# A change to a kernel

A Trainium2 kernel in Tile for eight cores. Each change is traced through the code before it is run; then its result is given, and at the end why.

## The inputs

From the reference program:

~~~python
D_MODEL = 1024
BATCH = 1
SEQ = 256
DEPTH = 1
CHUNK = 64
Q_BLOCK = 128
EPS = 1e-6
N_HEADS = 16
N_KV_HEADS = 4
HEAD_DIM = 64
ROPE_DIM = HEAD_DIM // 4
ROPE_THETA = 500000.0
IDX_HEADS = 8
IDX_DIM = 64
TOPK_MAX = 256
SSD_D_INNER = 2 * D_MODEL
SSD_HEAD_DIM = 64
SSD_HEADS = SSD_D_INNER // SSD_HEAD_DIM
SSD_GROUPS = 4
SSD_STATE = 128
SSD_CONV = 4
SSD_XBC = SSD_D_INNER + 2 * SSD_GROUPS * SSD_STATE
N_EXPERT_GROUPS = 4
EXPERTS_PER_GROUP = 8
EXPERT_TOPK = 2
EXPERT_HIDDEN = 256
Q_W = N_HEADS * HEAD_DIM
KV_W = N_KV_HEADS * HEAD_DIM
IQ_W = IDX_HEADS * IDX_DIM
SPLITS = (Q_W, KV_W, KV_W, IQ_W, IDX_DIM, IDX_HEADS, SSD_D_INNER, SSD_XBC, SSD_HEADS, D_MODEL, D_MODEL)
IN_PROJ_W = sum(SPLITS)
kernel_name = "hybrid_dsa_ssd_hiermoe_block"
~~~

The reference program's inputs, by name, type and shape, before any split over the cores:

~~~text
x: bfloat16 [1, 256, 1024]
attn_norm: bfloat16 [1, 1024]
w_in: bfloat16 [1, 1024, 9320]
q_norm: bfloat16 [1, 64]
k_norm: bfloat16 [1, 64]
idx_k_norm: bfloat16 [1, 64]
conv_w: bfloat16 [1, 4, 3072]
conv_b: bfloat16 [1, 3072]
dt_bias: bfloat16 [1, 32]
a_log: bfloat16 [1, 32]
d_skip: bfloat16 [1, 32]
ssd_norm: bfloat16 [1, 2048]
w_attn_branch: bfloat16 [1, 1024, 1024]
w_ssd_branch: bfloat16 [1, 2048, 1024]
w_out: bfloat16 [1, 1024, 1024]
ffn_norm: bfloat16 [1, 1024]
w_route_group: bfloat16 [1, 1024, 4]
b_route_group: bfloat16 [1, 4]
w_route_expert: bfloat16 [1, 1024, 32]
b_route_expert: bfloat16 [1, 32]
w_gate: bfloat16 [1, 4, 8, 1024, 256]
w_up: bfloat16 [1, 4, 8, 1024, 256]
w_down: bfloat16 [1, 4, 8, 256, 1024]
~~~

## The kernel

This version passes the check below. Parts that the changes do not touch are left out, as marked.

~~~python
import numpy as np
import concourse.bass as bass
from concourse import mybir
from concourse.kernels.custom_comms import mesh
F32 = mybir.dt.float32
BF = mybir.dt.bfloat16
ACT = mybir.ActivationFunctionType
ALU = mybir.AluOpType
AX = mybir.AxisListType
G = [list(range(8))]
C8 = ("core_a", "core_b", "hbm")
NEG = -1.0e30
EPS = 1e-6
def input_shard_spec():
    return {
        "w_attn_branch": (None, None, C8),
        "w_ssd_branch": (None, None, C8),
        "w_gate": (None, ("core_a", "core_b"), "hbm", None, None),
        "w_up": (None, ("core_a", "core_b"), "hbm", None, None),
        "w_down": (None, ("core_a", "core_b"), "hbm", None, None),
    }
def _tables():
# ... lines 23 to 36 left out
    ident = np.eye(128)
# ... lines 38 to 58 left out
    adm = np.where((r[None, :] // 64) <= (r[:, None] // 64), 0.0, NEG).astype(np.float32)
    own = np.arange(8)[:, None, None] * 16 + np.arange(2)[None, :, None] * 128 + np.arange(16)[None, None, :]
    own = own.reshape(8, 32)
    cs4 = np.stack([np.tile(cos_[:, own], (1, 1, 4)) for cos_ in (cos2, sin2)], 2)
# ... lines 63 to 70 left out
def kernel(tc, ins, outs):
    nc = tc.nc
    V, S, P, T, Q = nc.vector, nc.scalar, nc.gpsimd, nc.tensor, nc.sync
# ... lines 74 to 85 left out
    with tc.sbuf_pool(name="sb", bufs=1) as sb, tc.sbuf_pool(name="sp_", bufs=12) as sp_, tc.sbuf_pool(name="lp_", bufs=4) as lp_, tc.psum_pool(name="pp", bufs=8) as pp:
        def st(name, shape, dt=F32, tag=None):
            return sb.tile(shape, dt, name=name, tag=tag or name)
        def tm(name, shape, dt=F32):
            n = int(np.prod(shape[1:])) * (4 if dt == F32 else 2)
            assert n <= 2048
            return (lp_ if n > 1024 else sp_).tile(shape, dt, name=name, tag="x")
        def ps(name, dt=F32):
            return pp.tile([128, 512 if dt == F32 else 1024], dt, name=name, tag="b")
# ... lines 95 to 101 left out
        S.dma_start(out=gAb[:], in_=ins["attn_norm"][0].rearrange("(k p) -> p k", p=128))
        S.dma_start(out=tabb[:, 0:128], in_=tabb_d[:, 0:128])
        wi = ins["w_in"][0].rearrange("(k p) n -> p k n", p=128)
        def wload(name, off, n, tag=None):
            w = st(name, [128, 8, n], BF, tag=tag)
            Q.dma_start(out=w[:], in_=wi[:, :, bass.ds(off, n)])
            return w
        gB1 = st("gB1", [128, 3, 64], BF)
        S.dma_start(out=gB1[:, 0, :], in_=ins["idx_k_norm"][:, :].to_broadcast([128, 64]))
# ... lines 111 to 123 left out
        P.dma_start(out=cs4[:].rearrange("p a n -> p (a n)"), in_=cs_d[:, bass.ds(pidp * 512, 512)])
# ... lines 125 to 127 left out
        P.dma_start(out=rw[0:4, 256:512].rearrange("j (a c) -> j a c", a=2), in_=cw[:, 2048:3072].rearrange("j (a c) -> j a c", a=2)[:, :, bass.ds(grpp * 128, 128)])
        P.dma_start(out=rw[4:5, 256:512].rearrange("j (a c) -> j a c", a=2), in_=cb[:, 2048:3072].rearrange("j (a c) -> j a c", a=2)[:, :, bass.ds(grpp * 128, 128)])
        P.dma_start(out=rw[0:4, 0:256], in_=cw[:, bass.ds(pidp * 256, 256)])
        P.dma_start(out=rw[4:5, 0:256], in_=cb[:, bass.ds(pidp * 256, 256)])
        hv = st("hv", [128, 3, 4], BF)
        for j, nm in enumerate(["dt_bias", "a_log", "d_skip"]):
            P.dma_start(out=hv[:, j, :], in_=ins[nm][:, bass.ds(pidp * 4, 4)].to_broadcast([128, 4]))
        adm = st("adm", [32, 256])
        P.dma_start(out=adm[:], in_=adm_d[bass.ds(pidp * 32, 32), :])
        vec = st("vec", [10, 128], BF)
        P.dma_start(out=vec[8:10, :], in_=ins["ssd_norm"][0, bass.ds(pidp * 256, 256)].rearrange("(j p) -> j p", p=128))
        xo = st("xo", [32, 1024], BF, tag="xo")
        P.dma_start(out=xo[:], in_=x.rearrange("(t r) n -> t r n", t=2)[:, bass.ds(pidp * 16, 16), :])
# ... lines 141 to 157 left out
        rb = st("rb", [32, 36], BF)
        Q.dma_start(out=rb[:, 0:4], in_=ins["b_route_group"][:, :].to_broadcast([32, 4]))
        Q.dma_start(out=rb[:, 4:36], in_=ins["b_route_expert"][:, :].to_broadcast([32, 32]))
        wrb = st("wrb", [128, 8, 36], BF)
        Q.dma_start(out=wrb[:, :, 0:4], in_=ins["w_route_group"][0].rearrange("(k p) n -> p k n", p=128))
# ... lines 163 to 173 left out
        o = 0
        def tb(n):
            nonlocal o
            a = tab[:, o:o + n]; o += n
            return a
        ident, perm, c16, s16, u0, sel, mske, msko = [tb(n) for n in (128, 128, 32, 32, 256, 32, 8, 8)]
        tri = u0[:, 0:128]
        identb, neg2 = tabb[:, 0:128], tabb[:, 128:384]
        sel3 = tabb[0:96, 384:896]
        slt = tabb[:, 896:960]
        ones = st("ones", [128, 128])
        V.memset(ones[:], 1.0)
        onesb = st("onesb", [128, 128], BF)
        V.memset(onesb[:], 1.0)
# ... lines 188 to 190 left out
        V.memset(eps[:], EPS)
        def rpow(o_, i_, shape_ap):
            P.tensor_tensor(o_, i_, shape_ap, ALU.pow)
        ET = mybir.EngineType
        def projT(name, lhs):
            p_ = ps(name)
            for k in range(8):
                for hl in range(2):
                    T.matmul(p_[:, 0:256], lhsT=lhs(k), rhs=xhl[:, k, hl, :], start=(k == 0 and hl == 0), stop=(k == 7 and hl == 1))
            return p_
        def projN(p_, t, n, w):
            for k in range(8):
                for hl in range(2):
                    T.matmul(p_[:, 0:n], lhsT=xhl[:, k, hl, t * 128:(t + 1) * 128], rhs=w(k), start=(k == 0 and hl == 0), stop=(k == 7 and hl == 1))
# ... lines 205 to 208 left out
        junk = st("junk", [128, 1024], BF)
        es = st("es", [128, 2])
        ms = st("ms", [128, 2])
        rstd = st("rstd", [128, 2])
        RS = st("RS", [128, 256])
        cc = c16.rearrange("p (t d) -> p t d", t=2)
        sn = s16.rearrange("p (t d) -> p t d", t=2)
        with tc.manual_schedule(engines={ET.PE, ET.Activation, ET.DVE}):
            V.tensor_copy(gA[:], gAb[:])
            for k2 in range(4):
# ... lines 219 to 223 left out
                for kk in range(2):
                    k = 2 * k2 + kk
                    S.activation(xhl[:, k, 0, :], tp[:, kk * 256:(kk + 1) * 256], ACT.Copy, scale=gA[:, k:k + 1])
                for kk in range(2):
                    k = 2 * k2 + kk
# ... lines 229 to 231 left out
            for t in range(2):
                p_ = ps("pi")
                projN(p_, t, 76, lambda k: wA[:, k, 512:588])
                pi.append(p_)
            A1 = st("A1", [128, 2, 76])
            for t in range(2):
                S.activation(junk[:], xt[:, t, :], ACT.Square, accum_out=ss[:, t:t + 1])
                S.activation(A1[:, t, :], pi[t][:, 0:76], ACT.Copy)
            V.tensor_scalar(ms[:], ss[:], 1.0 / 1024, EPS, op0=ALU.mult, op1=ALU.add)
            V.tensor_scalar(es[:], ms[:], EPS, None, op0=ALU.mult)
            S.activation(rstd[:], ms[:], ACT.Ln)
            S.activation(rstd[:], rstd[:], ACT.Exp, scale=-0.5)
            iqp = ps("iqp")
            for j in range(4):
# ... lines 246 to 250 left out
            for t in range(2):
                T.matmul(iwp[:, 0:8], lhsT=cs4[:, 2 + t, :], rhs=A1[:, t, 64:72], start=t == 0, stop=t == 1)
            ik = A1[:, :, 0:64]
            sq1_ = tm("sq1_", [128, 2, 64])
            hs1 = st("hs1", [128, 2])
            V.tensor_tensor(sq1_[:], ik, ik, ALU.mult)
            V.reduce_sum(hs1[:], sq1_[:], axis=AX.X)
            V.scalar_tensor_tensor(hs1[:], hs1[:], 1.0 / 64, es[:], op0=ALU.mult, op1=ALU.add)
            S.activation(hs1[:], hs1[:], ACT.Ln)
            S.activation(hs1[:], hs1[:], ACT.Exp, scale=-0.5)
            S.activation(iqs[:], iqp[:, 0:128], ACT.Copy)
            gBi = st("gBi", [128, 64])
            V.tensor_copy(gBi[:], gB1[:, 0, :])
            for t in range(2):
                V.scalar_tensor_tensor(A1[:, t, 0:64], A1[:, t, 0:64], hs1[:, t:t + 1], gBi[:], op0=ALU.mult, op1=ALU.mult)
            r1_ = st("ri1", [128, 2, 16])
            r2_ = st("ri2", [128, 2, 16])
            V.tensor_tensor(r1_[:], A1[:, :, 0:16], cc, ALU.mult)
            for j in range(2):
                V.tensor_tensor(r2_[:, :, j * 8:j * 8 + 8], A1[:, :, 8 - j * 8:16 - j * 8], sn[:, :, j * 8:j * 8 + 8], ALU.mult)
            V.tensor_tensor(A1[:, :, 0:16], r1_[:], r2_[:], ALU.add)
            iqpp = ps("iqpp")
            T.matmul(iqpp[:, 0:128], lhsT=perm, rhs=iqs[:], start=True, stop=True)
            iqt1 = tm("iqt1", [128, 128])
            rsp = ps("rsp")
            for t in range(2):
                dg = tm(f"dg{t}", [128, 128])
                V.tensor_scalar(dg[:], ident, rstd[:, t:t + 1], None, op0=ALU.mult)
                T.matmul(rsp[:, t * 128:(t + 1) * 128], lhsT=ones[:], rhs=dg[:], start=True, stop=True)
            V.tensor_tensor(iqt1[:], iqs[:], cs4[:, 0, :], ALU.mult)
            iqt2 = tm("iqt2", [128, 128])
            V.tensor_tensor(iqt2[:], iqpp[:, 0:128], cs4[:, 1, :], ALU.mult)
            iqT = st("iqT", [128, 128])
            V.tensor_tensor(iqT[:], iqt1[:], iqt2[:], ALU.add)
            S.activation(RS[:], rsp[:, 0:256], ACT.Copy)
            pB = projT("xp", lambda k: w_B[:, k, :])
            ikT = st("ikT", [128, 256])
            tq = ps("tq")
            for t in range(2):
                for b in range(2):
                    T.matmul(tq[b * 64:(b + 1) * 64, t * 128:(t + 1) * 128], lhsT=A1[:, t, 0:64], rhs=ident, start=True, stop=True)
            S.activation(ikT[:], tq[:, 0:256], ACT.Copy)
            vp2 = ps("vp2", BF)
            for i in range(4):
                T.transpose(vp2[:, 16 * i:16 * i + 5], rw[:, i * 128:(i + 1) * 128], identb[0:5, 0:5])
            vvc = st("vvc", [128, 4, 5])
            iws = st("iws", [128, 2])
            iwj = st("iwj", [128, 8])
            wdg = st("wdg", [128, 2, 32])
            for a, mk in enumerate((mske, msko)):
                V.scalar_tensor_tensor(iwj[:], iwp[:, 0:8], 1.0, mk, op0=ALU.mult, op1=ALU.mult, accum_out=iws[:, a:a + 1])
            for a in range(2):
                V.tensor_scalar(wdg[:, a, :], sel, iws[:, a:a + 1], None, op0=ALU.mult)
            hvf = st("hvf", [128, 3, 4])
            V.tensor_copy(hvf[:], hv[:])
            dtb = st("dtb", [128, 2, 4])
            for t in range(2):
                V.scalar_tensor_tensor(dtb[:, t, :], A1[:, t, 72:76], rstd[:, t:t + 1], hvf[:, 0, :], op0=ALU.mult, op1=ALU.add)
            dab = st("dab", [128, 2, 4])
            V.tensor_scalar(dab[:], dtb[:], -1.0, None, op0=ALU.mult)
            V.tensor_tensor(dab[:], dab[:], dtb[:], ALU.min)
            rel = st("rel", [128, 2, 256], tag="rel")
            for a in range(2):
                sp = ps("sp")
                T.matmul(sp[:, 0:256], lhsT=iqT[a * 64:(a + 1) * 64, :], rhs=ikT[a * 64:(a + 1) * 64, :], start=True, stop=True)
                S.activation(rel[:, a, :], sp[:, 0:256], ACT.Relu)
            S.activation(dab[:], dab[:], ACT.Exp)
            S.activation(dab[:], dab[:], ACT.Ln, bias=1.0)
            Aab = st("Aab", [128, 4])
            S.activation(Aab[:], hvf[:, 1, :], ACT.Exp)
            S.preload_act_table_set("exp_and_others")
            V.tensor_copy(vvc[:], vp2[:, 0:64].rearrange("p (i j) -> p i j", i=4)[:, :, 0:5])
            xc = st("xc", [128, 4, 260], tag="xc")
            P.memset(xc[:, :, 0:3], 0.0)
            sc = st("sc", [128, 4, 256], tag="xt")
            acc = {}
            def cv0(i, p_):
                if p_ is None:
                    V.tensor_tensor(xc[:, i, 3:259], xc[:, i, 3:259], RS[:], ALU.mult)
                else:
                    V.tensor_tensor(xc[:, i, 3:259], p_[:, 0:256], RS[:], ALU.mult)
                acc[i] = tm(f"acc{i}", [128, 256])
                S.activation(acc[i][:], xc[:, i, 0:256], ACT.Identity, scale=vvc[:, i, 0:1], bias=vvc[:, i, 4:5])
            def cvj(i, j):
                V.scalar_tensor_tensor(acc[i][:], xc[:, i, j:j + 256], vvc[:, i, j:j + 1], acc[i][:], op0=ALU.mult, op1=ALU.add)
            def cvt(i):
                th = tm(f"th{i}", [128, 256])
                S.activation(th[:], acc[i][:], ACT.Tanh, scale=0.5)
                return th
            def cvs(i, th):
                V.scalar_tensor_tensor(sc[:, i, :], th[:], 1.0, acc[i][:], op0=ALU.add, op1=ALU.mult)
            dtv = st("dtv", [128, 2, 4])
            dtA = st("dtA", [128, 2, 4])
            dth = st("dth", [128, 2, 4])
            cv0(2, pB)
            pC = ps("xp")
            def cproj(ks):
                for k in ks:
                    for hl in range(2):
                        T.matmul(pC[:, 0:256], lhsT=w_C[:, k, :], rhs=xhl[:, k, hl, :], start=(k == 0 and hl == 0), stop=(k == 7 and hl == 1))
            cproj(range(4))
            scp = ps("scp")
            for a in range(2):
                T.matmul(scp[0:32, 0:256], lhsT=wdg[:, a, :], rhs=rel[:, a, :], start=a == 0, stop=a == 1)
            cproj(range(4, 8))
            cvj(2, 1)
            cvj(2, 2)
            cvj(2, 3)
            V.scalar_tensor_tensor(dtv[:], dtb[:], 0.0, dab[:], op0=ALU.max, op1=ALU.add)
            V.scalar_tensor_tensor(dtA[:], dtv[:], -1.0, Aab[:].unsqueeze(1).to_broadcast([128, 2, 4]), op0=ALU.mult, op1=ALU.mult)
            V.tensor_scalar(dth[:], dtv[:], 0.5, None, op0=ALU.mult)
            th2 = cvt(2)
            wk = st("wk", [32, 256])
            V.tensor_tensor(wk[:], scp[0:32, 0:256], adm[:], ALU.add)
            pq = []
            for t in range(2):
                p_ = ps("pq")
                projN(p_, t, 256, lambda k: wA[:, k, 588:844])
                pq.append(p_)
            acp = ps("acp")
            T.matmul(acp[:, 0:4], lhsT=tri, rhs=dtA[:, 0, :], start=True, stop=True)
            T.matmul(acp[:, 4:8], lhsT=ones[:], rhs=dtA[:, 0, :], start=True, stop=False)
            T.matmul(acp[:, 4:8], lhsT=tri, rhs=dtA[:, 1, :], start=False, stop=True)
            att = ps("att")
            T.matmul(att[0:4, 0:256], lhsT=dtA[:, 0, :], rhs=u0, start=True, stop=False)
            T.matmul(att[0:4, 128:256], lhsT=dtA[:, 1, :], rhs=tri, start=False, stop=True)
            a3 = st("a3", [96, 256], BF)
            P.memset(a3[:], 0.0)
            ar = st("ar", [4, 256])
            px = [projT("xp", lambda k: w_x[:, k, i * 128:(i + 1) * 128]) for i in range(2)]
            m8 = st("m8", [32, 8])
            nac = st("nac", [128, 2, 4])
            def rnd(n=1):
                for _ in range(n):
                    V.max(m8[:], wk[:])
                    V.match_replace(wk[:], m8[:], wk[:], -3.0e38)
            V.max(m8[:], wk[:])
            cvs(2, th2)
            V.match_replace(wk[:], m8[:], wk[:], -3.0e38)
            rnd()
            V.tensor_scalar(nac[:].rearrange("p a h -> p (a h)"), acp[:, 0:8], -1.0, None, op0=ALU.mult)
            S.activation(ar[:], att[0:4, 0:256], ACT.Copy)
            V.max(m8[:], wk[:])
            cv0(3, pC)
            V.match_replace(wk[:], m8[:], wk[:], -3.0e38)
            V.max(m8[:], wk[:])
            V.match_replace(wk[:], m8[:], wk[:], -3.0e38)
            cvj(3, 1)
            V.max(m8[:], wk[:])
            cvj(3, 2)
            V.match_replace(wk[:], m8[:], wk[:], -3.0e38)
            cvj(3, 3)
            th3 = cvt(3)
            rnd()
            cvs(3, th3)
            rnd()
            A = st("A", [128, 2, 3, 64], tag="A")
            VP = st("VP", [128, 2, 2, 128])
            P.memset(VP[:], 0.0)
            for t in range(2):
                S.activation(A[:, t].rearrange("p h d -> p (h d)"), pq[t][:, 0:192], ACT.Copy)
            for t in range(2):
                for hh in range(2):
                    S.activation(VP[:, t, hh, hh * 64:hh * 64 + 64], pq[t][:, 192:256], ACT.Copy, scale=rstd[:, t:t + 1])
            for i in range(2):
                S.activation(xc[:, i, 3:259], px[i][:, 0:256], ACT.Copy)
            rnd()
            mb = st("mb", [32, 256], BF)
            V.tensor_scalar(mb[:], wk[:], -1.0e38, NEG, op0=ALU.is_gt, op1=ALU.mult)
            MB = st("MB", [128, 2, 256], BF)
            mesh.tile_mesh_allgather_device(tc, MB[:], mb[:], "R (t p) k -> S (R p) t k", sizes={"t": 2}, replica_groups=G, stream="a")
            P.tensor_copy(a3[0:4, :], ar[:])
            P.tensor_tensor(ar[:], ar[:], a3[0:4, :], ALU.subtract)
            ah = st("ah", [4, 256], BF)
            P.tensor_copy(ah[:], ar[:])
            P.tensor_copy(a3[32:36, :], ah[:])
            P.tensor_tensor(ar[:], ar[:], ah[:], ALU.subtract)
            P.tensor_copy(a3[64:68, :], ar[:])
            gB = st("gB", [128, 3, 64])
            P.tensor_scalar(gB[:, 0:2, :], gB1[:, 1, :].unsqueeze(1).to_broadcast([128, 2, 64]), 0.125, None, op0=ALU.mult)
            P.tensor_copy(gB[:, 2, :], gB1[:, 2, :])
            sq = tm("sq", [128, 2, 3, 64])
            P.tensor_tensor(sq[:], A[:], A[:], ALU.mult)
            hr = st("hr", [128, 2, 3])
            V.reduce_sum(hr[:], sq[:], axis=AX.X)
            V.scalar_tensor_tensor(hr[:], hr[:], 1.0 / 64, es[:].unsqueeze(2).to_broadcast([128, 2, 3]), op0=ALU.mult, op1=ALU.add)
            ths = []
            for i in range(2):
                cv0(i, None)
                for j in range(1, 4):
                    cvj(i, j)
                ths.append(cvt(i))
            for i in range(2):
                cvs(i, ths[i])
        rpow(hr[:], hr[:], mhalf[:, 0:6].rearrange("p (a b) -> p a b", a=2))
        P.tensor_tensor(A[:], A[:], hr[:].unsqueeze(3).to_broadcast([128, 2, 3, 64]), ALU.mult)
        P.tensor_tensor(A[:], A[:], gB[:].unsqueeze(1).to_broadcast([128, 2, 3, 64]), ALU.mult)
        q1_ = st("rq1", [128, 2, 3, 16])
        q2_ = st("rq2", [128, 2, 3, 16])
        P.tensor_tensor(q1_[:], A[:, :, :, 0:16], cc.unsqueeze(2).to_broadcast([128, 2, 3, 16]), ALU.mult)
        for j in range(2):
            P.tensor_tensor(q2_[:, :, :, j * 8:j * 8 + 8], A[:, :, :, 8 - j * 8:16 - j * 8], sn[:, :, j * 8:j * 8 + 8].unsqueeze(2).to_broadcast([128, 2, 3, 8]), ALU.mult)
        P.tensor_tensor(A[:, :, :, 0:16], q1_[:], q2_[:], ALU.add)
        with tc.manual_schedule(engines={ET.PE}):
            vp3 = ps("vp3", BF)
            T.transpose(vp3[:, 0:10], vec[:], identb[0:10, 0:10])
            vv = st("vv", [128, 10])
            V.tensor_copy(vv[:], vp3[:, 0:10])
            gF, gS = vv[:, 0:8], vv[:, 8:10]
            xoT = st("xoT", [128, 8, 32])
            op_ = ps("op_", BF)
            for k in range(8):
                T.transpose(op_[:, k * 32:(k + 1) * 32], xo[:, k * 128:(k + 1) * 128], identb[0:32, 0:32])
            S.activation(xoT[:].rearrange("p k q -> p (k q)"), op_[:, 0:256], ACT.Copy)
            zs = st("zs", [128, 2, 256], tag="junk")
            for i in range(2):
                zp = projT("zp", lambda k: w_z[:, k, i * 128:(i + 1) * 128])
                zz = tm(f"zz{i}", [128, 256])
                S.activation(zz[:], zp[:, 0:256], ACT.Copy)
                P.tensor_tensor(zz[:], zz[:], RS[:], ALU.mult)
                zt = tm(f"zt{i}", [128, 256])
                S.activation(zt[:], zz[:], ACT.Tanh, scale=0.5)
                V.scalar_tensor_tensor(zs[:, i, :], zt[:], 1.0, zz[:], op0=ALU.add, op1=ALU.mult)
            hT = st("hT", [64, 3, 256])
            for h in range(3):
                tq2 = ps("tq2")
                for t in range(2):
                    T.transpose(tq2[0:64, t * 128:(t + 1) * 128], A[:, t, h, :], ident)
                S.activation(hT[:, h, :], tq2[0:64, 0:256], ACT.Copy)
            yap = ps("yap")
            nm_ = st("nm_", [128, 2, 2]); sm_ = st("sm_", [128, 2, 2]); rc_ = st("rc_", [128, 2, 2])
            lps, pes = [], []
            for t in range(2):
                n = 128 * (t + 1)
                lp = ps("lp")
                T.matmul(lp[:, 0:2 * n], lhsT=identb, rhs=MB[:, t, 0:n].unsqueeze(1).to_broadcast([128, 2, n]), start=True, stop=False)
                for h in range(2):
                    T.matmul(lp[:, h * n:(h + 1) * n], lhsT=hT[:, h, t * 128:(t + 1) * 128], rhs=hT[:, 2, 0:n], start=False, stop=h == 1)
                lps.append(lp)
            for t in range(2):
                n = 128 * (t + 1)
                lv = lps[t][:, 0:2 * n].rearrange("p (h n) -> p h n", h=2)
                V.reduce_max(nm_[:, t, :], lv, axis=AX.X)
                V.tensor_scalar(nm_[:, t, :], nm_[:, t, :], -1.0, None, op0=ALU.mult)
                pe = tm(f"pe{t}", [128, 2, n])
                for h in range(2):
                    S.activation(pe[:, h, :], lv[:, h, :], ACT.Exp, bias=nm_[:, t, h:h + 1], accum_out=sm_[:, t, h:h + 1])
                V.reciprocal(rc_[:, t, :], sm_[:, t, :])
                for h in range(2):
                    V.tensor_scalar(pe[:, h, :], pe[:, h, :], rc_[:, t, h:h + 1], None, op0=ALU.mult)
# ... lines 501 to 505 left out
            T.matmul(gp2[:, 0:128], lhsT=sc[:, 2, 128:256], rhs=sc[:, 3, 128:256], start=True, stop=True)
            S.activation(Gs[:, 0:256], gp[:, 0:256], ACT.Copy, scale=0.25)
            S.activation(Gs[:, 256:384], gp2[:, 0:128], ACT.Copy, scale=0.25)
            Xd = st("Xd", [128, 2, 256], tag="xo")
            for t in range(2):
                xtp = ps("xtp")
                for i in range(2):
                    T.transpose(xtp[:, i * 128:(i + 1) * 128], sc[:, i, t * 128:(t + 1) * 128], ident)
                V.tensor_tensor(Xd[:, t, :].rearrange("p (h d) -> p h d", h=4), xtp[:, 0:256].rearrange("p (h d) -> p h d", h=4), dth[:, t, :].unsqueeze(2).to_broadcast([128, 4, 64]), ALU.mult)
            Dc = st("Dc", [128, 2])
            V.tensor_scalar(Dc[0:64, :], hvf[0:64, 2, 0::2], 0.5, None, op0=ALU.mult)
            V.tensor_scalar(Dc[64:128, :], hvf[64:128, 2, 1::2], 0.5, None, op0=ALU.mult)
            dec4 = st("dec4", [128, 4, 384], tag="xo4")
            for h in range(4):
# ... lines 520 to 523 left out
                T.matmul(bp[:, 256:384], lhsT=identb, rhs=neg2[:, 0:128], start=False, stop=True)
                S.activation(dec4[:, h, 0:256], bp[:, 0:256], ACT.Exp, bias=nac[:, 0, h:h + 1])
                S.activation(dec4[:, h, 256:384], bp[:, 256:384], ACT.Exp, bias=nac[:, 1, h:h + 1])
            pTs = []
            for h in range(2):
                pt = ps("pt")
                T.transpose(pt[:, 0:128], pes[0][:, h, :], ident)
                T.transpose(pt[:, 128:256], pes[1][:, h, 0:128], ident)
                T.transpose(pt[:, 256:384], pes[1][:, h, 128:256], ident)
                pT = tm(f"pT{h}", [128, 384])
                if h:
                    S.activation(pT[:], pt[:, 0:384], ACT.Copy)
                else:
                    V.tensor_copy(pT[:], pt[:, 0:384])
                pTs.append(pT)
            ySx = st("ySx", [128, 2, 512], BF)
            yS = ySx[:, :, 0:512].rearrange("p a (b f) -> p a b f", b=2)
            ysq = st("ysq", [128, 2, 256], tag="rel")
            YSx = st("YSx", [128, 2, 8, 512], BF, tag="big")
            YS = YSx[:, :, :, 0:512].rearrange("p a r (b f) -> p r a b f", b=2)
            def ypart(i):
                yp = ps("yp")
                for h2 in range(2):
# ... lines 547 to 551 left out
                    T.matmul(oo[:, 128:256], lhsT=Xd[:, 1, h * 64:(h + 1) * 64], rhs=dec[:, 256:384], start=False, stop=True)
                ya_ = tm(f"ya{i}", [128, 256])
                V.scalar_tensor_tensor(ya_[:], sc[:, i, :], Dc[:, i:i + 1], yp[:, 0:256], op0=ALU.mult, op1=ALU.add)
                V.tensor_tensor(ya_[:], ya_[:], zs[:, i, :], ALU.mult)
                S.activation(ysq[:, i, :], ya_[:], ACT.Square)
                S.activation(yS[:, i, 0, :], ya_[:], ACT.Copy, scale=gS[:, i:i + 1])
                V.scalar_tensor_tensor(yS[:, i, 1, :], ya_[:], gS[:, i:i + 1], yS[:, i, 0, :], op0=ALU.mult, op1=ALU.subtract)
                mesh.tile_mesh_allgather_device(tc, YSx[:, i], ySx[:, i], "R p f -> S p R f", replica_groups=G, stream=f"s{i}")
            ypart(0)
            for h in range(2):
                pT = pTs[h]
                T.matmul(yap[:, 0:256], lhsT=VP[:, 0, h, :], rhs=pT[:, 0:256], start=h == 0, stop=False)
                T.matmul(yap[:, 128:256], lhsT=VP[:, 1, h, :], rhs=pT[:, 256:384], start=False, stop=h == 1)
            yA = st("yA", [128, 2, 256], BF)
            S.activation(yA[:, 0, :], yap[:, 0:256], ACT.Copy)
            V.tensor_tensor(yA[:, 1, :], yap[:, 0:256], yA[:, 0, :], ALU.subtract)
            YA = st("YA", [128, 8, 2, 256], BF, tag="xc")
            mesh.tile_mesh_allgather_device(tc, YA[:].rearrange("p r a f -> p r (a f)"), yA[:].rearrange("p a f -> p (a f)"), "R p f -> S p R f", replica_groups=G, stream="a")
            ypart(1)
            rsh = st("rsh", [128, 2])
            V.tensor_scalar(rsh[:], rstd[:], 0.5, None, op0=ALU.mult)
            gts = st("gts", [128, 2, 256], tag="A")
            gpp = []
            for t in range(2):
                p_ = ps("gpp")
                projN(p_, t, 256, lambda k: w_g[:, k, :, :].rearrange("p a n -> p (a n)"))
                gpp.append(p_)
            for t in range(2):
                S.activation(gts[:, t, :], gpp[t][:, 0:256], ACT.Tanh, scale=rsh[:, t:t + 1])
            sspp = ps("sspp")
            for t in range(2):
                for i in range(2):
                    T.matmul(sspp[:, t:t + 1], lhsT=ysq[:, i, t * 128:(t + 1) * 128], rhs=ones[:, 0:1], start=i == 0, stop=i == 1)
            sso = st("sso", [128, 2])
            V.tensor_copy(sso[:], sspp[:, 0:2])
            SSo = st("SSo", [128, 8, 2])
            mesh.tile_mesh_allgather_device(tc, SSo[:], sso[:], "R p f -> S p R f", replica_groups=G, stream="q")
        mg = st("mg", [128, 8, 2, 2, 16], BF)
        mga, sgs = [], []
        for t in range(2):
            sl = slice(t * 128, (t + 1) * 128)
            pa = ps("pa")
            for R in range(8):
                for hl in range(2):
                    T.matmul(pa[:, 0:128], lhsT=YA[:, R, hl, sl], rhs=wa[:, R, :], start=(R == 0 and hl == 0), stop=(R == 7 and hl == 1))
            m2 = tm(f"m2{t}", [128, 128])
            V.scalar_tensor_tensor(m2[:], gts[:, t, 0:128], 1.0, pa[:, 0:128], op0=ALU.add, op1=ALU.mult)
            mga.append(m2)
            sgs.append(ps("sg"))
        Rg = st("Rg", [128, 2, 4])
        ssg = st("ssg", [128, 2, 4])
        sv = SSo[:].rearrange("p (g two) t -> p t g two", two=2)
        V.tensor_tensor(ssg[:], sv[:, :, :, 0], sv[:, :, :, 1], ALU.add)
        V.tensor_scalar(ssg[:], ssg[:], 1.0 / 2048, EPS, op0=ALU.mult, op1=ALU.add)
        rpow(Rg[:], ssg[:], mhalf[:, 0:8].rearrange("p (a b) -> p a b", a=2))
        RD = st("RD", [128, 2, 4, 128], tag="w_C")
        for t in range(2):
            for g in range(4):
                V.tensor_scalar(RD[:, t, g, :], ident, Rg[:, t, g:g + 1], 0.5, op0=ALU.mult, op1=ALU.mult)
        for i in range(2):
            for t in range(2):
# ... lines 613 to 617 left out
        for t in range(2):
            sg = sgs[t]
            g4 = tm(f"g4{t}", [128, 4, 128])
            V.scalar_tensor_tensor(g4[:], gts[:, t, 128:256].unsqueeze(1).to_broadcast([128, 4, 128]), 1.0, sg[:].rearrange("p (g n) -> p g n", g=4), op0=ALU.add, op1=ALU.mult)
            tp2 = ps("tp2")
            T.matmul(tp2[:, 0:128], lhsT=mga[t][:], rhs=ident, start=True, stop=False)
            for g in range(4):
                T.matmul(tp2[:, 0:128], lhsT=g4[:, g, :], rhs=RD[:, t, g, :], start=False, stop=g == 3)
            src = tp2[:, 0:128].rearrange("p (s q) -> p s q", s=8)
            S.activation(mg[:, :, 0, t, :], src, ACT.Copy)
            V.tensor_tensor(mg[:, :, 1, t, :], src, mg[:, :, 0, t, :], ALU.subtract)
        MG = st("MG", [128, 8, 64], BF)
        mesh.tile_mesh_alltoall_device(tc, MG[:], mg[:].rearrange("p s a b q -> p s (a b q)"), "R p S f -> S p R f", replica_groups=G)
        xp1 = ps("xp1")
        for d in range(8):
# ... lines 633 to 635 left out
        xv = xp1[:].rearrange("p (d a q) -> p d a q", d=8, a=2)
        V.scalar_tensor_tensor(x1[:], xv[:, :, 0, :], 0.5, xoT[:], op0=ALU.mult, op1=ALU.add)
        V.scalar_tensor_tensor(x1[:], xv[:, :, 1, :], 0.5, x1[:], op0=ALU.mult, op1=ALU.add)
        hg = tm("hg", [128, 8, 32])
        V.tensor_tensor(hg[:], x1[:], gF.unsqueeze(2).to_broadcast([128, 8, 32]), ALU.mult)
        h16 = st("h16", [128, 8, 32], BF)
        S.activation(h16[:], hg[:], ACT.Copy)
        HT = st("HT", [128, 8, 256], BF, tag="xo4")
        mesh.tile_mesh_allgather_device(tc, HT[:], h16[:].rearrange("p d q -> p (d q)"), "R p f -> S p R f", replica_groups=G, stream="h")
        sq1 = tm("sq1", [128, 8, 32])
        V.tensor_tensor(sq1[:], x1[:], x1[:], ALU.mult)
        sr = st("sr", [128, 32])
        V.reduce_sum(sr[:], sq1[:].rearrange("p d q -> p q d"), axis=AX.X)
        np_ = ps("np_")
        T.matmul(np_[0:32, 0:1], lhsT=sr[:], rhs=ones[:, 0:1], start=True, stop=True)
        r1 = st("r1", [32, 1])
        V.tensor_scalar(r1[:], np_[0:32, 0:1], 1.0 / 1024, EPS, op0=ALU.mult, op1=ALU.add)
        rpow(r1[:], r1[:], mhalf[0:32, 0:1])
        rd = st("rd", [32, 32])
        V.tensor_scalar(rd[:], ident[0:32, 0:32], r1[:], None, op0=ALU.mult)
        rpb = ps("rpb")
        T.matmul(rpb[:, 0:32], lhsT=ones[0:32, :], rhs=rd[:], start=True, stop=True)
        r1f = st("r1f", [128, 32])
        V.tensor_copy(r1f[:], rpb[:, 0:32])
        R1 = st("R1", [128, 8, 32], tag="RS")
        mesh.tile_mesh_allgather_device(tc, R1[:], r1f[:], "R p f -> S p R f", replica_groups=G, stream="r")
        wrf = st("wrf", [128, 8, 36])
        P.tensor_copy(wrf[:], wrb[:])
# ... lines 664 to 666 left out
        lg = st("lg", [32, 36])
        V.scalar_tensor_tensor(lg[:], rp[0:32, 0:36], r1[:], rb[:], op0=ALU.mult, op1=ALU.add)
        gm = st("gm", [32, 4])
        V.reduce_max(gm[:, 0:1], lg[:, 0:4], axis=AX.X)
        V.tensor_scalar(gm[:, 1:2], gm[:, 0:1], -1.0, None, op0=ALU.mult)
        ge = st("ge", [32, 4])
        S.activation(ge[:], lg[:, 0:4], ACT.Exp, bias=gm[:, 1:2], accum_out=gm[:, 2:3])
        goh = st("goh", [32, 4])
        V.tensor_scalar(goh[:], lg[:, 0:4], gm[:, 0:1], NEG, op0=ALU.is_lt, op1=ALU.mult)
        el = st("el", [32, 32])
        V.tensor_tensor(el[:].rearrange("p (g e) -> p g e", g=4), lg[:, 4:36].rearrange("p (g e) -> p g e", g=4), goh[:].unsqueeze(2).to_broadcast([32, 4, 8]), ALU.add)
        t8 = st("t8", [32, 8])
        V.max(t8[:], el[:])
        nv = st("nv", [32, 4])
        V.tensor_scalar(nv[:, 0:1], t8[:, 0:1], -1.0, None, op0=ALU.mult)
        S.activation(nv[:, 1:2], t8[:, 1:2], ACT.Exp, bias=nv[:, 0:1])
        V.tensor_scalar(nv[:, 1:2], nv[:, 1:2], 1.0, gm[:, 2:3], op0=ALU.add, op1=ALU.mult)
        V.reciprocal(nv[:, 2:3], nv[:, 1:2])
        V.tensor_scalar(nv[:, 2:3], nv[:, 2:3], 0.5, None, op0=ALU.mult)
        ex = st("ex", [32, 32])
        S.activation(ex[:], el[:], ACT.Exp, bias=nv[:, 0:1])
        cm = st("cm", [32, 32])
        V.scalar_tensor_tensor(cm[:], el[:], t8[:, 1:2], ex[:], op0=ALU.is_ge, op1=ALU.mult)
        V.tensor_scalar(cm[:], cm[:], nv[:, 2:3], r1[:], op0=ALU.mult, op1=ALU.mult)
        cd = st("cd", [32, 32, 32], BF)
        V.tensor_tensor(cd[:], cm[:].unsqueeze(2).to_broadcast([32, 32, 32]), ident[0:32, 0:32].unsqueeze(1).to_broadcast([32, 32, 32]), ALU.mult)
        cbs = st("cbs", [128, 8, 128], BF, tag="w_B")
        cdf = cd[:].rearrange("p a b -> p (a b)")
        def bcast_c():
          for i in range(2):
            cp = ps("cp")
            T.matmul(cp[:], lhsT=onesb[0:32, :], rhs=cdf[:, i * 512:(i + 1) * 512], start=True, stop=True)
            S.activation(cbs[:].rearrange("p s f -> p (s f)")[:, i * 512:(i + 1) * 512], cp[:], ACT.Copy)
        CB = st("CB", [128, 8, 4, 32], BF, tag="w_C")
        gu = {}
        dn = [[ps("dn") for _ in range(2)] for _ in range(2)]
        with tc.manual_schedule(engines={ET.PE}):
            for e in range(5):
                if e < 4:
                    for f in range(2):
# ... lines 707 to 713 left out
                        ap_, up_ = pr
                        th = tm(f"eth{e}{f}", [128, 256])
                        gg = tm(f"eg{e}{f}", [128, 256])
                        V.tensor_tensor(gg[:], ap_[:, 0:256], R1[:].rearrange("p r q -> p (r q)"), ALU.mult)
                        S.activation(th[:], gg[:], ACT.Tanh, scale=0.5)
                        V.scalar_tensor_tensor(th[:], th[:], 1.0, gg[:], op0=ALU.add, op1=ALU.mult)
                        V.tensor_tensor(th[:], th[:], up_[:, 0:256], ALU.mult)
                        gu[e, f] = th
                if e == 0:
                    bcast_c()
                    mesh.tile_mesh_alltoall_device(tc, CB[:].rearrange("p r e q -> p r (e q)"), cbs[:], "R p S f -> S p R f", replica_groups=G)
                if e == 0:
                    continue
# ... lines 727 to 734 left out
            for hf in range(2):
                S.activation(po[:, 0, hf, :], dn[0][hf][:], ACT.Copy)
                V.tensor_copy(po[:, 1, hf, :], dn[1][hf][:])
            PO = st("PO", [128, 2, 2, 512], BF, tag="w_z")
# ... lines 739 to 754 left out
        FO = st("FO", [32, 8, 1024], BF, tag="big")
# ... lines 756 to 760 left out
~~~

## The check

Each version is built for the chip and then run in the instruction-level simulator with its race detector on. The run must end, and the outputs must be finite and agree with the reference within bounds. A version can fail by a data race, a semaphore race, a deadlock, NaN or inf, wrong values, a read of memory that it has not written, or a refusal by the build. The simulator fills memory that was never written with NaN and refuses most reads of bytes that still belong to an earlier tile. Tile gives a tile its slot at its first write; tiles of one tag take their slots in the order in which the code first writes them, while other ready work may be reordered; a deadlock over slots is found when the kernel is built. The race detector takes semaphore waits and drains, with what follows from them, as order. Queue order serves between TensorE's matmuls and transposes, except in the row-tile case below; on another engine it does not order a compute instruction's write after an earlier compute instruction's read, whatever the distance. It also counts as data races, when nothing orders them, two engines on one PSUM bank and 32-partition quadrant, reads included; two matmuls from different row tiles of one tiling mode into one bank and quadrant; and two Pool instructions in which different Q7 cores both read or both write the same 16 partitions, the cores being counted from each operand's start partition. A wait on an engine's compute instruction covers its earlier compute instructions. Most reads of SBUF or PSUM bytes last written under another tensor's name are refused, padding included.

## Change 1, to the kernel above

~~~diff
--- before.py
+++ after.py
@@ -301,24 +301,11 @@
                 V.scalar_tensor_tensor(iwj[:], iwp[:, 0:8], 1.0, mk, op0=ALU.mult, op1=ALU.mult, accum_out=iws[:, a:a + 1])
             for a in range(2):
                 V.tensor_scalar(wdg[:, a, :], sel, iws[:, a:a + 1], None, op0=ALU.mult)
-            hvf = st("hvf", [128, 3, 4])
-            V.tensor_copy(hvf[:], hv[:])
-            dtb = st("dtb", [128, 2, 4])
-            for t in range(2):
-                V.scalar_tensor_tensor(dtb[:, t, :], A1[:, t, 72:76], rstd[:, t:t + 1], hvf[:, 0, :], op0=ALU.mult, op1=ALU.add)
-            dab = st("dab", [128, 2, 4])
-            V.tensor_scalar(dab[:], dtb[:], -1.0, None, op0=ALU.mult)
-            V.tensor_tensor(dab[:], dab[:], dtb[:], ALU.min)
             rel = st("rel", [128, 2, 256], tag="rel")
             for a in range(2):
                 sp = ps("sp")
                 T.matmul(sp[:, 0:256], lhsT=iqT[a * 64:(a + 1) * 64, :], rhs=ikT[a * 64:(a + 1) * 64, :], start=True, stop=True)
                 S.activation(rel[:, a, :], sp[:, 0:256], ACT.Relu)
-            S.activation(dab[:], dab[:], ACT.Exp)
-            S.activation(dab[:], dab[:], ACT.Ln, bias=1.0)
-            Aab = st("Aab", [128, 4])
-            S.activation(Aab[:], hvf[:, 1, :], ACT.Exp)
-            S.preload_act_table_set("exp_and_others")
             V.tensor_copy(vvc[:], vp2[:, 0:64].rearrange("p (i j) -> p i j", i=4)[:, :, 0:5])
             xc = st("xc", [128, 4, 260], tag="xc")
             P.memset(xc[:, :, 0:3], 0.0)
@@ -343,6 +330,19 @@
             dtA = st("dtA", [128, 2, 4])
             dth = st("dth", [128, 2, 4])
             cv0(2, pB)
+            hvf = st("hvf", [128, 3, 4])
+            V.tensor_copy(hvf[:], hv[:])
+            dtb = st("dtb", [128, 2, 4])
+            for t in range(2):
+                V.scalar_tensor_tensor(dtb[:, t, :], A1[:, t, 72:76], rstd[:, t:t + 1], hvf[:, 0, :], op0=ALU.mult, op1=ALU.add)
+            dab = st("dab", [128, 2, 4])
+            V.tensor_scalar(dab[:], dtb[:], -1.0, None, op0=ALU.mult)
+            V.tensor_tensor(dab[:], dab[:], dtb[:], ALU.min)
+            S.activation(dab[:], dab[:], ACT.Exp)
+            S.activation(dab[:], dab[:], ACT.Ln, bias=1.0)
+            Aab = st("Aab", [128, 4])
+            S.activation(Aab[:], hvf[:, 1, :], ACT.Exp)
+            S.preload_act_table_set("exp_and_others")
             pC = ps("xp")
             def cproj(ks):
                 for k in ks:
@@ -356,12 +356,22 @@
             cvj(2, 1)
             cvj(2, 2)
             cvj(2, 3)
+            th2 = cvt(2)
+            wk = st("wk", [32, 256])
+            V.tensor_tensor(wk[:], scp[0:32, 0:256], adm[:], ALU.add)
+            m8 = st("m8", [32, 8])
+            nac = st("nac", [128, 2, 4])
+            def rnd(n=1):
+                for _ in range(n):
+                    V.max(m8[:], wk[:])
+                    V.match_replace(wk[:], m8[:], wk[:], -3.0e38)
+            V.max(m8[:], wk[:])
+            cvs(2, th2)
+            V.match_replace(wk[:], m8[:], wk[:], -3.0e38)
             V.scalar_tensor_tensor(dtv[:], dtb[:], 0.0, dab[:], op0=ALU.max, op1=ALU.add)
             V.scalar_tensor_tensor(dtA[:], dtv[:], -1.0, Aab[:].unsqueeze(1).to_broadcast([128, 2, 4]), op0=ALU.mult, op1=ALU.mult)
             V.tensor_scalar(dth[:], dtv[:], 0.5, None, op0=ALU.mult)
-            th2 = cvt(2)
-            wk = st("wk", [32, 256])
-            V.tensor_tensor(wk[:], scp[0:32, 0:256], adm[:], ALU.add)
+            rnd()
             pq = []
             for t in range(2):
                 p_ = ps("pq")
@@ -378,47 +388,44 @@
             P.memset(a3[:], 0.0)
             ar = st("ar", [4, 256])
             px = [projT("xp", lambda k: w_x[:, k, i * 128:(i + 1) * 128]) for i in range(2)]
-            m8 = st("m8", [32, 8])
-            nac = st("nac", [128, 2, 4])
-            def rnd(n=1):
-                for _ in range(n):
-                    V.max(m8[:], wk[:])
-                    V.match_replace(wk[:], m8[:], wk[:], -3.0e38)
-            V.max(m8[:], wk[:])
-            cvs(2, th2)
-            V.match_replace(wk[:], m8[:], wk[:], -3.0e38)
-            rnd()
-            V.tensor_scalar(nac[:].rearrange("p a h -> p (a h)"), acp[:, 0:8], -1.0, None, op0=ALU.mult)
-            S.activation(ar[:], att[0:4, 0:256], ACT.Copy)
             V.max(m8[:], wk[:])
             cv0(3, pC)
             V.match_replace(wk[:], m8[:], wk[:], -3.0e38)
-            V.max(m8[:], wk[:])
-            V.match_replace(wk[:], m8[:], wk[:], -3.0e38)
-            cvj(3, 1)
-            V.max(m8[:], wk[:])
-            cvj(3, 2)
-            V.match_replace(wk[:], m8[:], wk[:], -3.0e38)
-            cvj(3, 3)
-            th3 = cvt(3)
-            rnd()
-            cvs(3, th3)
-            rnd()
             A = st("A", [128, 2, 3, 64], tag="A")
             VP = st("VP", [128, 2, 2, 128])
             P.memset(VP[:], 0.0)
             for t in range(2):
                 S.activation(A[:, t].rearrange("p h d -> p (h d)"), pq[t][:, 0:192], ACT.Copy)
+            sq = tm("sq", [128, 2, 3, 64])
+            P.tensor_tensor(sq[:], A[:], A[:], ALU.mult)
             for t in range(2):
                 for hh in range(2):
                     S.activation(VP[:, t, hh, hh * 64:hh * 64 + 64], pq[t][:, 192:256], ACT.Copy, scale=rstd[:, t:t + 1])
+            S.activation(ar[:], att[0:4, 0:256], ACT.Copy)
+            V.max(m8[:], wk[:])
+            cvj(3, 1)
+            V.match_replace(wk[:], m8[:], wk[:], -3.0e38)
+            cvj(3, 2)
+            V.max(m8[:], wk[:])
+            cvj(3, 3)
+            th3 = cvt(3)
+            V.match_replace(wk[:], m8[:], wk[:], -3.0e38)
+            rnd()
+            hr = st("hr", [128, 2, 3])
+            V.max(m8[:], wk[:])
+            V.reduce_sum(hr[:], sq[:], axis=AX.X)
+            V.match_replace(wk[:], m8[:], wk[:], -3.0e38)
+            V.scalar_tensor_tensor(hr[:], hr[:], 1.0 / 64, es[:].unsqueeze(2).to_broadcast([128, 2, 3]), op0=ALU.mult, op1=ALU.add)
             for i in range(2):
                 S.activation(xc[:, i, 3:259], px[i][:, 0:256], ACT.Copy)
-            rnd()
+            V.max(m8[:], wk[:])
+            cvs(3, th3)
+            V.match_replace(wk[:], m8[:], wk[:], -3.0e38)
             mb = st("mb", [32, 256], BF)
             V.tensor_scalar(mb[:], wk[:], -1.0e38, NEG, op0=ALU.is_gt, op1=ALU.mult)
             MB = st("MB", [128, 2, 256], BF)
             mesh.tile_mesh_allgather_device(tc, MB[:], mb[:], "R (t p) k -> S (R p) t k", sizes={"t": 2}, replica_groups=G, stream="a")
+            V.tensor_scalar(nac[:].rearrange("p a h -> p (a h)"), acp[:, 0:8], -1.0, None, op0=ALU.mult)
             P.tensor_copy(a3[0:4, :], ar[:])
             P.tensor_tensor(ar[:], ar[:], a3[0:4, :], ALU.subtract)
             ah = st("ah", [4, 256], BF)
@@ -429,11 +436,6 @@
             gB = st("gB", [128, 3, 64])
             P.tensor_scalar(gB[:, 0:2, :], gB1[:, 1, :].unsqueeze(1).to_broadcast([128, 2, 64]), 0.125, None, op0=ALU.mult)
             P.tensor_copy(gB[:, 2, :], gB1[:, 2, :])
-            sq = tm("sq", [128, 2, 3, 64])
-            P.tensor_tensor(sq[:], A[:], A[:], ALU.mult)
-            hr = st("hr", [128, 2, 3])
-            V.reduce_sum(hr[:], sq[:], axis=AX.X)
-            V.scalar_tensor_tensor(hr[:], hr[:], 1.0 / 64, es[:].unsqueeze(2).to_broadcast([128, 2, 3]), op0=ALU.mult, op1=ALU.add)
             ths = []
             for i in range(2):
                 cv0(i, None)
@@ -472,11 +474,15 @@
                 S.activation(zt[:], zz[:], ACT.Tanh, scale=0.5)
                 V.scalar_tensor_tensor(zs[:, i, :], zt[:], 1.0, zz[:], op0=ALU.add, op1=ALU.mult)
             hT = st("hT", [64, 3, 256])
-            for h in range(3):
-                tq2 = ps("tq2")
+            tq2 = ps("tq2")
+            for h in range(2):
                 for t in range(2):
-                    T.transpose(tq2[0:64, t * 128:(t + 1) * 128], A[:, t, h, :], ident)
-                S.activation(hT[:, h, :], tq2[0:64, 0:256], ACT.Copy)
+                    T.transpose(tq2[0:64, h * 256 + t * 128:h * 256 + (t + 1) * 128], A[:, t, h, :], ident)
+            tk2 = ps("tk2")
+            for t in range(2):
+                T.transpose(tk2[0:64, t * 128:(t + 1) * 128], A[:, t, 2, :], ident)
+            V.tensor_copy(hT[:, 0:2, :].rearrange("p h n -> p (h n)"), tq2[0:64, :])
+            S.activation(hT[:, 2, :], tk2[0:64, 0:256], ACT.Copy)
             yap = ps("yap")
             nm_ = st("nm_", [128, 2, 2]); sm_ = st("sm_", [128, 2, 2]); rc_ = st("rc_", [128, 2, 2])
             lps, pes = [], []
@@ -576,16 +582,17 @@
                 p_ = ps("gpp")
                 projN(p_, t, 256, lambda k: w_g[:, k, :, :].rearrange("p a n -> p (a n)"))
                 gpp.append(p_)
+                if t == 0:
+                    sspp = ps("sspp")
+                    for t in range(2):
+                        for i in range(2):
+                            T.matmul(sspp[:, t:t + 1], lhsT=ysq[:, i, t * 128:(t + 1) * 128], rhs=ones[:, 0:1], start=i == 0, stop=i == 1)
+                    sso = st("sso", [128, 2])
+                    V.tensor_copy(sso[:], sspp[:, 0:2])
+                    SSo = st("SSo", [128, 8, 2])
+                    mesh.tile_mesh_allgather_device(tc, SSo[:], sso[:], "R p f -> S p R f", replica_groups=G, stream="q")
             for t in range(2):
                 S.activation(gts[:, t, :], gpp[t][:, 0:256], ACT.Tanh, scale=rsh[:, t:t + 1])
-            sspp = ps("sspp")
-            for t in range(2):
-                for i in range(2):
-                    T.matmul(sspp[:, t:t + 1], lhsT=ysq[:, i, t * 128:(t + 1) * 128], rhs=ones[:, 0:1], start=i == 0, stop=i == 1)
-            sso = st("sso", [128, 2])
-            V.tensor_copy(sso[:], sspp[:, 0:2])
-            SSo = st("SSo", [128, 8, 2])
-            mesh.tile_mesh_allgather_device(tc, SSo[:], sso[:], "R p f -> S p R f", replica_groups=G, stream="q")
         mg = st("mg", [128, 8, 2, 2, 16], BF)
         mga, sgs = [], []
         for t in range(2):
~~~

### Trace

1. Hunks in order.
   - H1 removes `hvf`, `dtb`, `dab`, `Aab` and the table preload from before the `xc` setup.
   - H2 puts them after `cv0(2, pB)`.
   - H3 moves `th2`, `wk`, `m8`, `nac` and `rnd` ahead of the `dtv`/`dtA`/`dth` lines, which now follow the first top-8 round. One `rnd()` comes before `pq`.
   - H4 rewrites the interleaving of rounds with `cv0(3)`, `cvj(3, …)`, `cvs(3)`. It moves the `A` copies, `sq` (pool `lp_`, tag "x"), `ar` and `hr` earlier, and the `nac` read of bank `acp` later, past the `MB` gather.
   - H5 removes the old `sq`/`hr` lines.
   - H6 packs heads 0 and 1 into one bank `tq2`, gives head 2 its own bank `tk2`, and makes the evacuation one Vector copy and one Scalar copy.
   - H7 moves `sspp`, `sso` and the `SSo` gather between the two `gpp` projections, reusing the loop name `t`.

2. H1/H2, names. `dtb` reads `A1[:, t, 72:76]`, `rstd` and `hvf[:, 0, :]`. `A1` and `rstd` are written far above, and `hvf` is written just before from `hv`. Does anything between the old and the new place read `hvf`, `dtb`, `dab` or `Aab`? The lines there are `rel`, `vvc`, `xc`, `sc`, `acc`, the helper definitions, the three tiles `dtv`, `dtA`, `dth`, and `cv0(2, pB)`. `cv0` reads `vvc`, `xc`, `RS` and `p_` only. No reader is overtaken.

3. H2, Scalar order. The queue is now Relu twice, Identity for `acc[2]`, Exp on `dab`, Ln with `bias=1.0`, Exp to `Aab`, the preload, then Tanh from `cvt(2)`. Could a function run with the wrong table? Per the Trainium skill's page on Activation LUTs, cheap functions such as identity and copy are in every set, and the exp set also holds tanh. The preload of "exp_and_others" still stands after the last Ln and before the first Tanh. The arithmetic is unchanged.

4. H3, cycle between Vector, Scalar and TensorE. All three are in written order here.
   - Vector: `cv0(2)`, `hvf`, `dtb`, `dab`, `cvj(2,1..3)`, `wk`, max, `cvs(2)`, match_replace, `dtv`, `dtA`, `dth`, `rnd`.
   - TensorE: first half of `pC`, `scp`, second half, `pq` twice, `acp`, `att`, `px` twice.
   - `wk` needs `scp`, which needs `wdg` and `rel`, both earlier. `cvs(2)` needs `th2`, which needs `cvj(2,3)`, earlier on Vector. `dtv` needs `dab` from Scalar, which stands before Tanh and needs only earlier Vector work. `acp` needs `dtA`, which waits for nothing TensorE issues after `scp`.
   
   There is no cycle.

5. H3, banks. The count at `px[1]`: `pC`, `scp`, `pq0`, `pq1`, `acp`, `att`, `px0`, `px1` make eight of eight. Older ones are freed independently of these: `pB` by `cv0(2)`, `vp2` by the `vvc` copy, the two `sp` by Relu. `scp` is freed by the `wk` add, which precedes `dtA` on Vector. Even were all eight held, the next tile `vp3` waits for `cv0(3, pC)` or a later reader, none of which needs `vp3`.

6. H4, `acp` held longer. `nac` is now read after `mb`. What must allocate meanwhile? `vp3`, `op_`, two `zp`, `tq2`, `tk2` and two `lp` follow. All banks except `acp` are released by Vector and Scalar lines before or around it: `scp`, `pC`, `pq0`, `pq1`, `att`, `px0`, `px1`. Vector reaches the `nac` line without any later TensorE work, since its rounds use only `wk` and `m8` and the lines between them need nothing that TensorE issues after `px`. `nac` is first consumed by the `dec4` activations, after its write. One held bank cannot stall this.

7. H4, number of rounds. The old sequence: split with `cvs(2)` 1, `rnd` 2, split with `cv0(3)` 3, bare pair 4, split with `cvj(3,2)` 5, `rnd` 6, `rnd` 7, `rnd` 8. The new one: `cvs(2)` 1, `rnd` 2, `cv0(3)` 3, `cvj(3,1)` 4, the pair holding `cvj(3,3)` 5, `rnd` 6, the pair holding `reduce_sum` 7, the pair holding `cvs(3)` 8. Both remove 8 × 8 = 64 keys, so `mb` is the same. In each pair no interposed line writes `m8` or `wk`.

8. H4, taps of the convolution. `cv0(3)` gives tap 0, then `cvj(3,1)`, `cvj(3,2)`, `cvj(3,3)`, then `th3`, then `cvs(3, th3)`. Each tap is there once. `cvs(3)` still writes `sc[:, 3, :]` before `gp2` reads it.

9. H4, `sq` and `hr`. `A` is written wholly by the two `pq` copies (0:192 is 3 × 64), then Pool computes `sq`, then Vector reduces it. Is `A` changed between the old and new place of the square? The next writer is `P.tensor_tensor(A[:], A[:], hr…)`, after both. `sq` takes 2·3·64·4 = 1536 bytes, so it lies in `lp_` with four slots; in the printed lines the next tile from that pool is `pe1` at 2048. Pool takes only SBUF operands here, which is legal, and both start at partition 0 as does the output, so each core keeps its own 16 partitions.

10. H4, does Vector waiting on Pool close a loop? `reduce_sum` waits for `sq`, for the `A` copies, for `pq`. On Scalar the `A` copies stand after `acc[3]`, which needs `cv0(3)`, earlier on Vector. `th3` stands after the `VP` copies and `ar`. Those need the `VP` memset, `rstd` and `att`, whose operand `dtA` is earlier on Vector. `cvs(3)` needs `th3`, which needs `cvj(3,3)`. The `px` copies need nothing later. Pool is outside the manual schedule and places ready work, so `sq` is not queued behind a line that depends on this reduction. No loop.

11. H4, `a3` chain. `ar` is filled later but still before `P.tensor_copy(a3[0:4, :], ar[:])`, and the zeroing of `a3` is untouched. The copies to partitions 32 and 64 keep their text and dependencies.

12. H6, indices. The transposes write columns h·256 + t·128: 0, 128, 256, 384, each 128 wide, filling 512 fp32 = 2048 bytes on partitions 0–63, one bank. Each clears the bank's written bits; does that spoil an earlier one? The PSUM page of the Trainium skill says clearing touches bits, not data, and nothing accumulates here. The copy takes `tq2[0:64, :]`, 64 × 512, into `hT[:, 0:2, :]` flattened, 64 × 512. Head 0 lands at 0:256 and head 1 at 256:512, and head 2 comes from `tk2`. Vector and Scalar read different banks, and the data is fp32 throughout. No unwritten column is read.

13. H7, name `t`. The inner loop leaves `t` = 1, but the outer iterator still yields 1 next, so `gpp` gets two entries and the block runs once. `projN` uses its own parameter. `ysq` halves 0 and 1 are written in `ypart(0)` and `ypart(1)`, both earlier in the text. Only TensorE is in manual order here, and the Scalar writes of `ysq` do not need `gpp1`. Column groups 0 and 1 of `sspp` are opened and finished in turn. The gather on stream "q" keeps its place relative to the other collectives. The `ypart` interior is partly left out, but the `ysq` writes are printed.

14. H7, `gts` with tag "A". Its first write still follows the transposes reading `A`, and the `Tanh` lines wait only for `gpp` and `rsh`. `SSo` is still written before `sv` reads it.

15. Weighing. No step ended in a fault. The riskiest new access is the long hold of `acp` together with Vector's wait on Pool for `sq`. The first closes with the other seven banks being freed without `nac`, the second with `A` depending only on Vector lines before the reduction. The round count stays eight and the packed `tq2` is fully covered. The forecast is that the version passes; a small risk remains in the unseen lines and in scheduling.

Verdict before the run: it passes the check (chance of passing: 88 in 100).

### Result

The version passed the check.

## Why change 1 passed

A near version read memory that it had not written, or went out of bounds:

~~~text
concourse.bass_interp.WorkerFailure: Worker process crashed during simulation: 1 (exit code 1), 2 (exit code 1), 3 (exit code 1), 4 (exit code 1), 5 (exit code 1), 6 (exit code 1), 7 (exit code 1), 8 (exit code 1)
Worker 1 raised RuntimeError: Attempt to read data for sbuf tensor dtA_451 (id: 71) accessed memory that's uninitialized
(The other workers' errors are in this exception's `raised`, and on stderr.)
~~~

From that version to this one:

~~~diff
--- before.py
+++ after.py
@@ -360,4 +360,17 @@
             wk = st("wk", [32, 256])
             V.tensor_tensor(wk[:], scp[0:32, 0:256], adm[:], ALU.add)
+            m8 = st("m8", [32, 8])
+            nac = st("nac", [128, 2, 4])
+            def rnd(n=1):
+                for _ in range(n):
+                    V.max(m8[:], wk[:])
+                    V.match_replace(wk[:], m8[:], wk[:], -3.0e38)
+            V.max(m8[:], wk[:])
+            cvs(2, th2)
+            V.match_replace(wk[:], m8[:], wk[:], -3.0e38)
+            V.scalar_tensor_tensor(dtv[:], dtb[:], 0.0, dab[:], op0=ALU.max, op1=ALU.add)
+            V.scalar_tensor_tensor(dtA[:], dtv[:], -1.0, Aab[:].unsqueeze(1).to_broadcast([128, 2, 4]), op0=ALU.mult, op1=ALU.mult)
+            V.tensor_scalar(dth[:], dtv[:], 0.5, None, op0=ALU.mult)
+            rnd()
             pq = []
             for t in range(2):
@@ -376,17 +389,4 @@
             ar = st("ar", [4, 256])
             px = [projT("xp", lambda k: w_x[:, k, i * 128:(i + 1) * 128]) for i in range(2)]
-            m8 = st("m8", [32, 8])
-            nac = st("nac", [128, 2, 4])
-            def rnd(n=1):
-                for _ in range(n):
-                    V.max(m8[:], wk[:])
-                    V.match_replace(wk[:], m8[:], wk[:], -3.0e38)
-            V.max(m8[:], wk[:])
-            cvs(2, th2)
-            V.match_replace(wk[:], m8[:], wk[:], -3.0e38)
-            V.scalar_tensor_tensor(dtv[:], dtb[:], 0.0, dab[:], op0=ALU.max, op1=ALU.add)
-            V.scalar_tensor_tensor(dtA[:], dtv[:], -1.0, Aab[:].unsqueeze(1).to_broadcast([128, 2, 4]), op0=ALU.mult, op1=ALU.mult)
-            V.tensor_scalar(dth[:], dtv[:], 0.5, None, op0=ALU.mult)
-            rnd()
             V.max(m8[:], wk[:])
             cv0(3, pC)
~~~

The place most easily broken is `dtA`. The change delays its write past `cvs(2, th2)` and the first `V.match_replace`, while TensorE reads it in `T.matmul(acp[:, 0:4], lhsT=tri, rhs=dtA[:, 0, :], ...)` and the `att` matmuls. In this version the three lines for `dtv`, `dtA` and `dth`, followed by `rnd()`, stand above `pq = []`, so the write is traced before the `acp` and `att` reads and Tile makes those reads wait for it.

In the near version the same lines stood below `px = [projT(...)...]`, after the matmuls that read `dtA`. Tile takes its dependencies from the order of the code, so a read written first has no earlier write to wait for. The message names that tensor: "sbuf tensor dtA_451 ... accessed memory that's uninitialized". The rule is in the message and in the check's refusal of never-written bytes. The two hunks between the versions move only this group, `cvs(2, th2)`, the `m8` and `nac` tiles, the definition of `rnd` and `wk`'s first two rounds, and the order of `dtA` against `acp` and `att` is what separates the failure from the pass.

The late line that reads `acp` into `nac` is safe for its own reason: `acp` is written before it, and the `dec4` activations that read `nac` come after it.

On a chip. No chip run of this version is shown, and a pass in the simulator leaves that open.

The trace in hindsight. Step 4 decided it: "`acp` needs `dtA`", with the Vector line traced ahead of the matmul and no cycle. It treats this as a question of deadlock and does not single out write before read in the code, which is what the near version broke; step 15 names the `acp` hold and the `sq` wait as riskiest instead.

Step 9 is right on size: 2·3·64·4 = 1536 bytes.

Step 7 recounts to eight rounds on both sides.

Step 1 is false on one point: it lists `ar` among the lines that H4 moves earlier. The `ar` copy stood before `cv0(3, pC)` and now stands after the `A` and `VP` copies, so it moves later, as step 11 says. Nothing in the verdict rests on that slip.

Step 13 notes that the interior of `ypart` is partly left out but rests on printed `ysq` writes. Step 10 leans on Pool placing ready work freely. The result settles the doubts about bank holding in steps 5 and 6 and the loop in step 10, for the simulator.

To carry over. When a reordering delays the write of a small operand, here `dtA`, check that it still stands above every matmul that reads it, since in Tile a read written first waits for nothing.
